# A change to a kernel

A Trainium2 kernel in raw Bass. Each change is traced through the code before it is run; then its result is given, and at the end why.

## The inputs

From the reference program:

~~~python
D_MODEL = 1024
BATCH = 1
SEQ = 256
DEPTH = 2
HEAD_DIM = 64
ROPE_THETA = 10000.0
EPS = 1e-6
Q_BLOCK = 128
A_HEADS = 4
MOBA_BLOCK = 256
MOBA_TOPK = 3
B_HEADS = 8
B_KV_HEADS = 2
WINDOW = 128
C_HEADS = 4
C_HALF = HEAD_DIM // 2
N_BRANCH = 3
D_FF = 2816
CONV_W = 3
A_W = A_HEADS * HEAD_DIM
B_QW = B_HEADS * HEAD_DIM
B_KVW = B_KV_HEADS * HEAD_DIM
C_W = C_HEADS * HEAD_DIM
IN_SIZES = (A_W, A_W, A_W, B_QW, B_KVW, B_KVW, C_W, C_W, C_W, N_BRANCH * D_MODEL)
IN_COLS = sum(IN_SIZES)
SPLIT_POINTS = tuple(np.cumsum(IN_SIZES)[:-1].tolist())
RWKV_HEADS = 8
RWKV_HEAD_DIM = 64
RWKV_WIDTH = RWKV_HEADS * RWKV_HEAD_DIM
DECAY_LORA = 64
AAA_LORA = 64
GATE_LORA = 128
RWKV_GN_EPS = 64e-5
RWKV_COLS = 3 * RWKV_WIDTH + DECAY_LORA + AAA_LORA + GATE_LORA
CONF_WIDTH = 256
CONF_CONV_WIDTH = 31
CONF_COLS = 2 * CONF_WIDTH
SHORT_WIDTH = 256
SHORT_CONV_WIDTH = 3
SHORT_COLS = 3 * SHORT_WIDTH
N_BRANCHES = 3
GATE_COLS = N_BRANCHES * D_MODEL
N_EXPERTS = 8
TOP_K = 2
def setup_inputs(seed=0):
    out = dict(first_inputs(seed))
    for name, value in second_inputs(seed + 1).items():
        if name != "x":
            out[name + "_2"] = value
    return out
def setup_inputs(seed=0):
    import zlib
    import numpy as np
    out = dict(_drawn_inputs(seed))
    spreads = {}
    factors = {'qn_a': 7.883,
     'kn_a': 8.0,
     'qn_b': 8.0,
     'kn_b': 8.0,
     'sinks': 7.046,
     'qn_c': 3.396,
     'kn_c': 3.256,
     'subln': 3.274,
     'conv_b': 4.725,
     'rwkv_w2_2': 8.0,
     'rwkv_a0_2': 5.546,
     'rwkv_k_k_2': 43.535,
     'rwkv_k_a_2': 7.489,
     'rwkv_ln_g_2': 30.483,
     'rwkv_ln_b_2': 29.517,
     'conf_dw_b_2': 5.206,
     'conf_ln_g_2': 21.696,
     'conf_ln_b_2': 23.408}
    for name, (base, spread) in spreads.items():
        noise = np.random.default_rng([zlib.crc32(name.encode()), seed]).standard_normal(out[name].shape)
        drawn = base * np.exp(spread * noise) if base else spread * noise
        out[name] = __import__('jax').numpy.asarray(drawn.astype(out[name].dtype))
    for name, factor in factors.items():
        out[name] = (out[name] * factor).astype(out[name].dtype)
    return out
~~~

## The kernel

This version passes the check below. Parts that the changes do not touch are left out, as marked.

~~~python
from contextlib import ExitStack
import numpy as np
import concourse.bass as bass
from concourse import mybir
F32 = mybir.dt.float32
F32R = mybir.dt.float32r
ALU = mybir.AluOpType
ACT = mybir.ActivationFunctionType
AX = mybir.AxisListType
P = 128
SEQ = 256
TB = SEQ // P
D = 1024
KT = D // P
# ... lines 15 to 20 left out
HD = 64
N_QK = 13
# ... lines 23 to 61 left out
BRANCHES = {"b1": [(c, b) for c in range(4) for b in (0, 1)] + [(c, 2) for c in range(4)],
# ... lines 63 to 66 left out
        self.at = [i % early if i < turnover else (i - turnover) % late for i in range(FFN)]
# ... lines 68 to 82 left out
        out.append(aside.get(u, sum(v not in aside for v in range(u)) % RING))
# ... lines 84 to 90 left out
        self.at, self.size = {}, 0
    def add(self, name, width):
        self.at[name] = (self.size, width)
# ... lines 94 to 114 left out
class Steps:
    def __init__(self, sem, known, where):
        self.sem, self.known, self.where = sem, known, where
        self.now, self.steps, self.kind, self.start = 0, {}, "once", 0
    def done(self, *key):
        self.now += 1
        self.steps[key] = (self.kind, self.now - self.start)
        return self.sem, 1
    def _value(self, kind, n, lag=0):
        if kind == "once":
            return n
        base, per = self.known.get("base", 1), self.known.get("per", 1)
# ... lines 127 to 129 left out
    def of(self, *key):
        return self.sem, self._value(*(self.steps.get(key) or self.known.get(key, ("once", 1))))
    def before(self, *key):
        return self.sem, self._value(*self.known.get(key, ("turn", 1)), lag=1)
# ... lines 134 to 138 left out
        self.kind, self.start = "turn", self.now
# ... lines 140 to 144 left out
        self.kind, self.start = "after", self.now
        self.where["turn"] = self.where["turns"]
def emit(nc, known, stream, par_d, cst_d, rows_d, x_d, out_d, n_stages):
    ctx = ExitStack()
    with ctx:
# ... lines 150 to 169 left out
        Z = sb("Z", 21504)
        z_at = nc.sbuf_base - 4 * 21504
        def rounded(name, at, width, base=None):
# ... lines 173 to 194 left out
        banks = [ctx.enter_context(nc.psum_tensor(f"bank{i}", [P, 512], F32))[:, :] for i in range(8)]
        def pr(name, i=0, n=1):
            a, _ = PAR.at[name]
            return par[:, a + i:a + i + n]
        def ct(name, i=0, n=None):
            a, w = CST.at[name]
            return cst[:, a + i:a + (w if n is None else i + n)]
        small_at = {}
        def sm(name, width):
            if name not in small_at:
                used = sum(w for _, w in small_at.values())
                assert used + width <= 512
                small_at[name] = (used, width)
            a, w = small_at[name]
            return small[:, a:a + w]
        T = steps("matmul_done")
        A = steps("scalar_done")
        V = steps("vector_done")
        G = steps("pool_done")
# ... lines 214 to 223 left out
        def home(h):
            return ring[:, h * UNIT:(h + 1) * UNIT] if h < RING else Z[:, 13312 + (h - RING) * UNIT:13312 + (h - RING + 1) * UNIT]
# ... lines 226 to 247 left out
        def cols3(i):
            return slice(i * P, (i + 1) * P)
        QK_TILES = {0: 0, 1: 1, 2: 2, 3: 3, 6: 4, 7: 5, 8: 6, 9: 7, 10: 8, 12: 9, 13: 10, 14: 11, 15: 12}
        QK_PAIRS = [(0, 2), (2, 2), (4, 2), (6, 2), (8, 1), (9, 2), (11, 2)]
        JOBS = []
        for h in range(4):
            JOBS.append(("a", h, h // 2, 64 * (h % 2), h // 2, 2 + h // 2, 64 * (h % 2), 64, h * 64))
        for h in range(8):
            JOBS.append(("b", (h // 2) + 4 * (h % 2), 2 + h // 2, 64 * (h % 2), 4 + h // 2, 8, 64 * (h % 2), 64,
                         256 + 64 * (h % 2)))
        for h in range(4):
# ... lines 259 to 281 stand in the diff
                    out.append(("rotate", PAIR_UNIT.index(k - 3)))
                if k - 2 in PAIR_UNIT:
# ... lines 284 to 297 stand in the diff
            def __call__(self, quarters):
                for _ in range(quarters):
                    n = 7 + self.pos // 4
                    if n < N_IN2:
                        self.quarter(n, self.pos % 4)
# ... lines 303 to 308 left out
        def level_fill(p, lv):
            return int((p, lv) != (1, 3)), int((p, lv) != (1, 2))
        qk = Z[:, 0:N_QK * SEQ]
        vtm = Z[:, 3328:3328 + TB * 640].rearrange("p (b n) -> p b n", b=TB)
        o = 3328 + TB * 640
# ... lines 314 to 322 stand in the diff
        squares = Z[:, o + 5760 + 3 * D:o + 5760 + 3 * D + N_QK * SEQ]
        xr = xres.rearrange("p (b n) -> p b n", b=TB)
        xk = xT.rearrange("p (k n) -> p k n", k=KT)
        yk = yT.rearrange("p (k n) -> p k n", k=KT)
        gk = gates.rearrange("p (k n) -> p k n", k=24)
# ... lines 328 to 342 left out
        rkv = Z[:, 0:3584].rearrange("p (t n) -> p t n", n=SEQ)
        r_, k_, v_ = rkv[:, 0:4, :], rkv[:, 4:8, :], rkv[:, 8:12, :]
        wa, pg = rkv[:, 12, :], rkv[:, 13, :]
        conf = Z[:, 3584:4608].rearrange("p (t n) -> p t n", n=SEQ)
        short = Z[:, 4608:6144].rearrange("p (t n) -> p t n", n=SEQ)
        a_ = Z[:, 6144:7168].rearrange("p (t n) -> p t n", n=SEQ)
        b_ = Z[:, 7168:8192].rearrange("p (t n) -> p t n", n=SEQ)
        tm = Z[:, 8192:11264].rearrange("p (x b n) -> p x b n", x=3, b=TB)
        rwo = Z[:, 11264:12288].rearrange("p (b n) -> p b n", b=TB)
        gram = Z[:, 12288:14336].rearrange("p (h n) -> p h n", h=8)
        invs = [x.rearrange("p (h n) -> p h n", h=8) for x in (Z[:, 16384:16896], v_.rearrange("p t n -> p (t n)")[:, 512:1024])]
        lev = Z[:, 16896:17408].rearrange("p (h n) -> p h n", h=8)
        tri = v_.rearrange("p t n -> p (t n)")[:, 0:512].rearrange("p (h n) -> p h n", h=8)
        off = Z[:, 17408:17920].rearrange("p (h n) -> p h n", h=8)
# ... lines 357 to 376 left out
        def grow(v, shape, axis):
            return v.unsqueeze(axis).broadcast_to(shape)
# ... lines 379 to 382 left out
        def _(sp):
# ... lines 384 to 387 left out
            for to, src, w, _, _ in sizes:
                sp.dma_start(to[:, 0:w], src[:, 0:w]).then_inc(s_head, 16)
# ... lines 390 to 392 left out
            for u in range(n_main):
# ... lines 394 to 397 left out
                if HOME[u] >= RING:
                    l = u // LAYER1 if u < MIX2_0 else int(u >= MIX2_1)
                    sp.wait_ge(*(T.of("sumsq", l, len(QK_PAIRS) - 1) if u < MIX2_0 else T.of("o", l, 3)))
                sp.dma_start(slot(u), stream[u]).then_inc(s_slot[HOME[u]], 16)
                if u == 2:
                    for to, src, w, x, sem in sizes:
                        sp.dma_start(to[:, w:x], src[:, w:x]).then_inc(sem, 16)
                if u == N_IN1:
                    for to, src, w, x, sem in sizes:
                        sp.dma_start(to[:, x:], src[:, x:]).then_inc(sem, 16)
            if n_stages == 4:
# ... lines 409 to 415 left out
                def turn(n, peeled, expert, next_expert):
# ... lines 417 to 445 left out
            if n_stages >= 3:
                sp.wait_ge(*G.of("final"))
            sp.wait_ge(s_out, 32)
        @block.tensor
        def _(pe):
            mm = nc.tensor.matmul
            def turn_block(src, tag, l, tb, ready, free=None):
                pe.wait_ge(*ready)
                for k in range(KT):
# ... lines 455 to 457 left out
                    t = nc.tensor.transpose(turn_bank(k)[:, at:at + P], src[:, tb, k * P:(k + 1) * P], ct("ident"))
                    if k % 2:
                        t.then_inc(*T.done("turned", tag, l, tb, k))
# ... lines 461 to 526 left out
            def project(l, blk, splits, u0, last_ready, bank_free=None, last_turned=None):
# ... lines 528 to 530 left out
                late = BRANCHES[blk][-1][1]
                for n, (c, b) in enumerate(BRANCHES[blk]):
                    bank = banks[4 + n % 4]
# ... lines 534 to 573 left out
            def block1(l):
# ... lines 575 to 594 left out
                for kind, n in SCHED:
                    if kind == "half":
                        half(n // 2, n % 2)
                    elif kind == "sumsq":
                        c, m = QK_PAIRS[n]
# ... lines 600 to 602 left out
                        if n >= 1:
                            pe.wait_ge(*A.of("qrms", l, n - 1))
                        mm(banks[6][:, 0:m * SEQ], ct("ones64" if c < 9 else "ones32"), squares[:, c * SEQ:(c + m) * SEQ],
                           start=True, stop=True).then_inc(*T.done("sumsq", l, n))
                    elif kind == "rotate":
                        rotate(l, n)
# ... lines 609 to 648 stand in the diff
                pe.wait_ge(*A.of("y", l, 5))
                project(l, "b1", (2, 4, 2), u0 + N_IN1, lambda: pe.wait_ge(*V.of("cnormed", l)))
                project_out(l, "b1", u0 + N_IN1 + N_PROJ)
                f0 = u0 + N_IN1 + N_PROJ + N_OUT
                first_unit(wides["f1"], "f1", l, [V.of("normed", "f1", l, tb) for tb in range(TB)], V.of("x_out", "b1", l, 1),
                           f0, *ffn_parts(0), 6)
# ... lines 655 to 672 left out
            def rotate(l, i):
                c, m = QK_PAIRS[i]
                pe.wait_ge(*V.of("qn", l, i))
                if i >= 1:
                    pe.wait_ge(*V.of("rotsin", l, i - 1))
                mm(banks[7][:, 0:m * SEQ], ct("rot64" if c < 9 else "rot32"), qk[:, c * SEQ:(c + m) * SEQ],
# ... lines 679 to 699 left out
            def rwkv(l, fill, conformer):
# ... lines 701 to 742 left out
                for p in range(TB):
# ... lines 744 to 769 left out
                    for lv in range(5):
                        inner, outer = level_fill(p, lv)
                        for g in range(2):
                            hs = range(4 * g, 4 * g + 4)
                            if lv == 0:
                                pe.wait_ge(*G.of("tri1", l, p, g))
# ... lines 776 to 778 left out
                            pe.wait_ge(*G.of("off", l, p, lv, g))
# ... lines 780 to 784 left out
                        for g in range(2):
                            hs = range(4 * g, 4 * g + 4)
                            pe.wait_ge(*(V.of("inv", l, p, lv - 1, g) if lv else G.of("first", l, p, g)))
# ... lines 788 to 800 left out
                    for cc in range(2):
# ... lines 802 to 810 left out
                        for t in range(4):
                            dst = banks[0][ch, t * P:(t + 1) * P]
# ... lines 813 to 826 left out
                        for t in range(4):
                            dst, two = banks[3][:, t * P:(t + 1) * P], slice(t * P, (t + 1) * P)
# ... lines 829 to 831 left out
                        for t in range(4):
                            dst = banks[2][ch, t * P:(t + 1) * P]
# ... lines 834 to 845 left out
            def mixer(l, u0):
# ... lines 847 to 872 left out
                def conformer(step):
                    bank = banks[4 + fill.next_unit() % 4]
# ... lines 875 to 914 left out
            if n_stages == 4:
# ... lines 916 to 937 left out
                def turn(n, peeled):
# ... lines 939 to 999 left out
                                r = nc.tensor.transpose(banks[7][:, tb * P:(tb + 1) * P], pickw[:, tb, :], ct("ident"))
# ... lines 1001 to 1019 left out
        def _(sc):
            act_ = nc.scalar.activation
            def xT_out(tag, l, gain):
                for k in (0, 1, 4, 5):
                    sc.wait_ge(*T.of("turned", tag, l, 1, k | 1))
# ... lines 1025 to 1027 left out
            def x_block_out(tb, k):
                sc.wait_ge(*T.of("turned", "f2", 1, tb, k | 1))
                at = slice(tb * P, (tb + 1) * P)
                src = turn_bank(k).rearrange("p (c n) -> p c n", c=2)[:, :, at]
                act_(xk[:, k:k + 2, at], src, ACT.Copy).then_inc(*A.done("x_block", tb, k))
            def x_hi_out(tag, l, tb, gain, dst=x_hi, ks=range(KT)):
                for k in ks:
                    at = slice(tb * P, (tb + 1) * P)
                    if k % 2 == 0:
                        sc.wait_ge(*T.of("turned", tag, l, tb, k | 1))
                    src = turn_bank(k).rearrange("p (c n) -> p c n", c=2)[:, :, at]
                    if gain:
                        act_(dst[:, k, at], src[:, k % 2, :], ACT.Copy, scale=pr(gain, k)).then_inc(*A.done("x_hi", tag, l, tb, k))
                    elif k % 2:
                        act_(dst[:, k - 1:k + 1, at], src, ACT.Copy).then_inc(*A.done("x_hi", tag, l, tb, k))
            def tokens_out(tag, l, u):
                sc.wait_ge(*T.of("unit", u))
                act_(first_tokens, banks[3], ACT.Copy).then_inc(*A.done("first_tokens", tag, l))
            def out_split(o0, n, free):
# ... lines 1047 to 1049 left out
                act_(out_hi[n], slot(o0 + n), ACT.Copy).then_inc(*A.done("hi", o0 + n))
            def sum_split(blk, l, n):
                sc.wait_ge(*V.of("merged", blk, l, 8 + n))
                at = 8 * BRANCHES[blk][0][1] + 2 * n
                act_(sum_hi[:, 2 * n:2 * n + 2, :], gk[:, at:at + 2, :], ACT.Copy).then_inc(*A.done("sum_hi", blk, l, n))
            def ffn_split(f0, n):
# ... lines 1056 to 1058 left out
                act_(part(w_hi, n), slot(f0 + n), ACT.Copy).then_inc(*A.done("hi", f0 + n))
# ... lines 1060 to 1076 left out
            def block1(l):
                u0 = l * LAYER1
                def split(n):
                    if n < N_IN1:
# ... lines 1081 to 1083 left out
                        act_(in_half(n) if n else first_hi, slot(u0 + n), ACT.Copy).then_inc(*A.done("hi", u0 + n))
# ... lines 1085 to 1095 left out
                else:
# ... lines 1097 to 1102 left out
                    for q in range(4):
                        at = slice(q * 512, (q + 1) * 512)
                        act_(first_hi[:, at], slot(u0)[:, at], ACT.Copy).then_inc(*A.done("hi", u0, q))
                    x_hi_out("b1", l, 1, f"attn_norm{l}", x1_hi)
                    split(1)
                def unit(n):
                    u = u0 + n
                    bank = banks[4 + n % 2] if n else banks[2]
                    sc.wait_ge(*(T.of("unit", u) if n else T.of("first", "b1", l)))
                    if n == 0 and l:
                        sc.wait_ge(*V.of("merged", "b1", l - 1, 11))
                    if n in (2, 8):
                        c = 0 if n == 2 else 384
                        act_(vtm[:, :, c:c + 256], bank.rearrange("p (b n) -> p b n", b=TB), ACT.Copy)\
                            .then_inc(*A.done("in1", l, n))
# ... lines 1118 to 1124 stand in the diff
                        act_(qk[:, c * SEQ:(c + 2) * SEQ], bank, ACT.Copy).then_inc(*A.done("in1", l, n))
                    else:
                        act_(gk[:, 2 * (n - 9):2 * (n - 9) + 2, :], bank.rearrange("p (b n) -> p b n", b=2), ACT.Tanh,
                             scale=0.5).then_inc(*A.done("in1", l, n))
                for kind, n in SCHED:
                    if kind == "half" and n % 2 == 0 and n:
# ... lines 1131 to 1136 left out
                    if kind == "sumsq":
                        c, m = QK_PAIRS[n]
                        if n >= 2:
                            sc.wait_ge(*V.of("qn", l, n - 2))
                        sc.wait_ge(*T.of("sumsq", l, n))
                        act_(rs[:, n % 2, 0:m * SEQ], banks[6][:, 0:m * SEQ], ACT.Sqrt, bias=sm("rms_eps", 1),
                             scale=1.0 / (HD if c < 9 else 32)).then_inc(*A.done("qrms", l, n))
                    if kind == "vb":
# ... lines 1145 to 1185 stand in the diff
                for n in range(2):
                    out_split(o0, n, None)
                sum_split("b1", l, 0)
                out_split(o0, 2, V.of("cnormed", l))
                for n in range(1, 4):
# ... lines 1191 to 1201 left out
                def evacuate(kind, j):
                    if kind == "down":
                        return
                    dst, c0 = (cg, 0) if kind == "gate" else (cv, 22)
# ... lines 1206 to 1211 left out
                    for c in range(2):
                        ch = c0 + 2 * j + c
                        act_(dst[:, j % 2, c, :], ffn_bank(kind, j)[:, c * SEQ:(c + 1) * SEQ],
                             ACT.Identity, scale=pr(f"conv_w{l}", 2 * 44 + ch), bias=pr(f"conv_b{l}", ch))\
# ... lines 1216 to 1228 left out
            def layer_norm_sum(tag, l, tb):
                sc.wait_ge(*V.of("negmean", tag, l, tb))
                sc.wait_ge(*A.last())
                act_(lnjunk, xr[:, tb, :], ACT.Square, bias=sm("negmean", 2)[:, tb:tb + 1],
                     accum_out=sm("lnsq", 2)[:, tb:tb + 1]).then_inc(*A.done("lnsq", tag, l, tb))
# ... lines 1234 to 1242 left out
            def mixer(l, u0):
# ... lines 1244 to 1246 left out
                def split(n):
# ... lines 1248 to 1250 left out
                    act_(part(mix_hi, n), slot(u0 + n), ACT.Copy).then_inc(*A.done("hi", u0 + n))
# ... lines 1252 to 1261 left out
                def unit(n):
                    u = u0 + n
                    bank = banks[4 + n % 4] if n else banks[2]
# ... lines 1265 to 1270 left out
                    if n < 7:
                        for c in range(2):
                            act_(rkv[:, 2 * n + c, :], bank[:, c * SEQ:(c + 1) * SEQ], ACT.Identity,
                                 scale=sm(f"omu{l}", 14)[:, 2 * n + c:2 * n + c + 1]).then_inc(*A.done("unshift", l, n))
                    elif n == 8:
                        act_(conf[:, 2:4, :], bv, ACT.Sigmoid).then_inc(*A.done("in2", l, n))
                    elif n < 12:
                        dst = conf[:, 0:2, :] if n == 7 else short[:, 2 * (n - 9):2 * (n - 9) + 2, :]
                        act_(dst, bv, ACT.Copy).then_inc(*A.done("in2", l, n))
# ... lines 1280 to 1294 left out
                for x, dst, bias in ((0, t0, f"w0{l}"), (1, aa, f"a0{l}")):
                    sc.wait_ge(*T.of("lora", l, x))
                    for t in range(4):
                        act_(dst[:, t, :], banks[2 * x + t // 2][:, (t % 2) * SEQ:(t % 2 + 1) * SEQ], ACT.Sigmoid,
                             bias=pr(bias, t)).then_inc(*A.done("sig" if x == 0 else "aa", l))
                for t in range(4):
                    act_(t3[:, t, :], k_[:, t, :], ACT.Square, scale=pr(f"k_k{l}", t)).then_inc(*A.done("kksq", l))
# ... lines 1302 to 1305 left out
                act_(flat(ep), flat(t1), ACT.Exp, scale=-KAPPA).then_inc(*A.done("ep", l))
                sc.wait_ge(*G.of("cumex", l))
                act_(flat(t2), flat(t2), ACT.Exp, scale=-KAPPA).then_inc(*A.done("ex", l))
                sc.wait_ge(*A.of("ep", l))
                act_(flat(t1), flat(t1), ACT.Exp, scale=KAPPA).then_inc(*A.done("en", l))
                fill(START_FILL[2])
                for n, x in enumerate((2, 2, 0, 0, 1, 1)):
                    sc.wait_ge(*T.of("tm", l, n))
                    act_(tm[:, x, n % 2, :], banks[2 + n % 2], ACT.Copy).then_inc(*A.done("tm", l, n))
                fill(START_FILL[3])
                for p in range(TB):
                    fill(GRAM_FILL)
                    for lv in range(5):
                        for g in range(2):
# ... lines 1320 to 1322 left out
                            act_(lev[:, hs, :], got, ACT.Copy).then_inc(*A.done("lev", l, p, lv, g))
                        if p and lv == 2:
                            sc.wait_ge(*V.of("confcent", l))
                            act_(conf[:, 0:2, :], ctmp, ACT.Square).then_inc(*A.done("confsq", l))
# ... lines 1327 to 1331 left out
                    if p:
                        sc.wait_ge(*V.of("confn", l))
                        for i in range(2):
                            act_(yk[:, 4 + i, :], ctmp[:, i, :], ACT.Silu, scale=pr(f"conf_g{l}", i),
                                 bias=pr(f"conf_lb{l}", i)).then_inc(*A.done("confy", l))
                    for cc in range(2):
# ... lines 1338 to 1340 left out
                        act_(xs[ch, :], banks[0][ch, :], ACT.Copy).then_inc(*A.done("xs", l, c))
                        fill(sum(CHUNK_FILL[:2]))
                        sc.wait_ge(*T.of("o", l, c))
                        act_(rwo[ch, p, :], banks[2][ch, :], ACT.Copy).then_inc(*A.done("o", l, c))
# ... lines 1345 to 1376 left out
            if n_stages == 4:
# ... lines 1378 to 1382 left out
                for tb in range(TB):
                    act_(sm("wexp", 16)[:, 8 * tb:8 * tb + 8], sm("logit", 16)[:, 8 * tb:8 * tb + 8], ACT.Exp,
                         bias=sm("negtop", 2)[:, tb:tb + 1]).then_inc(*A.done("wexp"))
# ... lines 1386 to 1390 left out
                def turn(n, peeled):
# ... lines 1392 to 1450 left out
        def _(ve):
# ... lines 1452 to 1462 left out
            def x_block_out(tb, k):
                ve.wait_ge(*T.of("turned", "f2", 1, tb, k | 1))
# ... lines 1465 to 1520 left out
            def rms_apply(tag, l, tb):
                ve.wait_ge(*G.of("rstd", tag, l, tb))
# ... lines 1523 to 1571 left out
            def block1(l):
# ... lines 1573 to 1607 left out
                def lambda_sums():
# ... lines 1609 to 1616 left out
                    v.tensor_scalar(sm("negsink", 8), pr(f"sinks{l}", 0, 8), -1.0, None, ALU.mult).then_inc(*V.done("negsink", l))
                    v.tensor_scalar(sm("sublnk", 1), pr(f"subln{l}", 0), 1.0 - lam_init, None, ALU.mult)\
                        .then_inc(*V.done("sublnk", l))
                def neg_lambda():
                    ve.wait_ge(*A.of("lamexp", l))
                    v.scalar_tensor_tensor(out=sm("neglam", 1), in0=sm("lamexp", 2)[:, 1:2], scalar=-lam_init,
                                           in1=sm("lamexp", 2)[:, 0:1], op0=ALU.add, op1=ALU.subtract)\
                        .then_inc(*V.done("neglam", l))
                def qk_norm(i):
                    c, m = QK_PAIRS[i]
                    w, dim = m * SEQ, HD if c < 9 else 32
                    b = i % 2
                    ve.wait_ge(*A.of("qrms", l, i))
                    v.reciprocal(rs[:, b, 0:w], rs[:, b, 0:w]).then_inc(*V.done("qrstd", l, i))
                    own()
                    for j in range(m):
                        q = qk[:, (c + j) * SEQ:(c + j + 1) * SEQ]
                        v.scalar_tensor_tensor(out=q, in0=q, scalar=pr(f"q_gain{l}", c + j),
                                               in1=rs[:, b, j * SEQ:(j + 1) * SEQ], op0=ALU.mult, op1=ALU.mult)\
                            .then_inc(*V.done("qn", l, i))
                def qk_rot(i):
                    c, m = QK_PAIRS[i]
                    w, dim = m * SEQ, "64" if c < 9 else "32"
                    ve.wait_ge(*T.of("rotated", l, i))
                    if i >= 2:
                        ve.wait_ge(*G.of("roped", l, i - 2))
                    v.tensor_tensor(halves(rot[:, i % 2, 0:w]), halves(banks[7][:, 0:w]),
                                    grow(ct("sin" + dim), [P, m, SEQ], 1), ALU.mult)\
                        .then_inc(*V.done("rotsin", l, i))
                for kind, n in SCHED:
# ... lines 1647 to 1651 left out
                            ve.wait_ge(s_const, 16)
                        qk_norm(n)
                    if kind == "vb":
                        lambda_sums()
                    if kind == "rotate":
# ... lines 1657 to 1682 stand in the diff
                        ve.wait_ge(*A.of("exp", l, n))
                        if br == "b":
                            v.tensor_tensor(rsm, rsm, se, ALU.add).then_inc(*V.done("den", l, n))
# ... lines 1686 to 1702 stand in the diff
                own()
                for i in range(2):
                    ve.wait_ge(*A.of("csquare", l, i))
                    v.scalar_tensor_tensor(out=yk[:, 6 + i, :], in0=yk[:, 6 + i, :], scalar=sm("sublnk", 1),
                                           in1=rs[:, 0, i * SEQ:(i + 1) * SEQ], op0=ALU.mult, op1=ALU.mult)\
# ... lines 1708 to 1721 left out
                def second_split(i):
                    if i:
                        for q in ((0, 1) if i == 4 else (i + 1,) if i < 3 else ()):
                            at = slice(q * 512, (q + 1) * 512)
# ... lines 1726 to 1729 left out
                def evacuate(kind, j):
                    if kind == "down":
                        return
                    dst, c0 = (cg, 0) if kind == "gate" else (cv, 22)
                    ve.wait_ge(*A.of("tap2", kind, l, j))
                    bank = ffn_bank(kind, j)
# ... lines 1736 to 1758 left out
            def layer_norm(tag, l, out_key, ready, add, lo=None):
# ... lines 1760 to 1778 left out
                def scale(tb):
                    ve.wait_ge(*G.of("lnrstd", tag, l, tb))
# ... lines 1781 to 1809 left out
            def add_rows(tb, half, total):
                d = xr[:, tb, half * 512:(half + 1) * 512]
                return v.scalar_tensor_tensor(out=d, in0=d, scalar=ALPHA, in1=banks[2 * tb + half], op0=ALU.mult, op1=ALU.add,
                                              accum_out=total)
            def mixer(l, u0):
# ... lines 1815 to 1838 left out
                def shift(n):
                    ve.wait_ge(*A.of("unshift", l, n))
                    bank = banks[4 + n % 4] if n else banks[2]
# ... lines 1842 to 1852 left out
                for t in range(4):
                    v.tensor_scalar(kk[:, t, :], k_[:, t, :], pr(f"k_k{l}", t), None, ALU.mult).then_inc(*V.done("kkr", l))
# ... lines 1855 to 1868 left out
                v.tensor_tensor(flat(a_), flat(kk), flat(t2), ALU.mult).then_inc(*V.done("at", l))
# ... lines 1870 to 1881 left out
                ve.wait_ge(*G.of("cumex", l))
# ... lines 1883 to 1886 left out
                v.tensor_tensor(flat(k_), flat(k_), flat(t1), ALU.mult).then_inc(*V.done("kt", l))
# ... lines 1888 to 2066 left out
            if n_stages == 4:
# ... lines 2068 to 2160 left out
                def turn(n, peeled):
# ... lines 2162 to 2235 left out
        def _(po):
# ... lines 2237 to 2246 left out
            def block1(l):
                rms("b1", l)
                def roped(i):
# ... lines 2250 to 2256 left out
                    g.tensor_tensor(q, q, rot[:, i % 2, 0:w], ALU.add).then_inc(*G.done("roped", l, i))
# ... lines 2258 to 2274 left out
            def mixer(l, u0):
# ... lines 2276 to 2279 left out
                def masked(p, lv, gg):
# ... lines 2281 to 2332 left out
def constants():
# ... lines 2334 to 2340 left out
    for dim in (64, 32):
        half = dim // 2
        rot = np.zeros((P, P), f)
# ... lines 2344 to 2389 left out
def lay_out(x):
    stream, par = np.empty((N_UNITS, P, UNIT), np.float32), {}
    at = [0]
# ... lines 2393 to 2397 left out
        for kind, j in ffn_order():
# ... lines 2399 to 2401 left out
        for kind, j in moe_order():
            put(down[j:j + 1] if kind == "down" else pair[j, int(kind == "far")][None])
    for l in range(DEPTH):
# ... lines 2405 to 2419 left out
        par[f"sinks{l}"] = np.tile(x["sinks"][l].reshape(1, 8), (P, 1))
# ... lines 2421 to 2461 left out
~~~

## The check

Each version is built for the chip and then run in the instruction-level simulator with its race detector on. The run must end, and the outputs must be finite and agree with the reference within bounds. A version can fail by a data race, a semaphore race, a deadlock, NaN or inf, wrong values, a read of memory that it has not written, or a refusal by the build. The simulator fills memory that was never written with NaN and refuses most reads of bytes that still belong to an earlier tile.

## Change 1, to the kernel above

~~~diff
--- before.py
+++ after.py
@@ -259,23 +259,28 @@
             for c in range(2):
                 JOBS.append((f"c{c}", h, 6 + h // 2, 64 * (h % 2), 9 + h // 2, 11 + h // 2, 64 * (h % 2) + 32 * c, 32,
                              384 + h * 64))
+        PAIRS = [(JOBS[2 * t], JOBS[2 * t + 1]) for t in range(len(JOBS) // 2)]
+        N_PAIRS = len(PAIRS)
         PAIR_UNIT = [0, 1, 3, 4, 5, 6, 7]
         PAIR_OF = {c + j: i for i, (c, m) in enumerate(QK_PAIRS) for j in range(m)}
         FIRST_STEP, VB_AT = 9, 7
         def attention_schedule():
-            out, steps_left = [], list(range(len(JOBS) + 3))
-            def step():
-                if not steps_left:
+            out, steps_left = [], list(range(N_PAIRS + 3))
+            def step(halves_done):
+                t = N_PAIRS + 3 - len(steps_left)
+                if not steps_left or halves_done < 1 + 7 * t // 4:
                     return
-                t = steps_left.pop(0)
-                if t < len(JOBS):
+                steps_left.pop(0)
+                if t < N_PAIRS:
                     out.append(("score", t))
-                if 1 <= t <= len(JOBS):
+                if 1 <= t <= N_PAIRS:
                     out.append(("norm", t - 1))
-                if 2 <= t <= len(JOBS) + 1:
+                if 2 <= t <= N_PAIRS + 1:
                     out.append(("turn", t - 2))
                 if 3 <= t:
                     out.append(("value", t - 3))
+                if not steps_left:
+                    out.append(("csquare", 0))
             for k in range(N_IN1):
                 out.append(("half", 2 * k))
                 if k - 3 in PAIR_UNIT:
@@ -284,14 +289,23 @@
                     out.append(("sumsq", PAIR_UNIT.index(k - 2)))
                 if k == VB_AT:
                     out.append(("vb", 0))
-                if k >= FIRST_STEP:
-                    step()
+                step(2 * (k - FIRST_STEP) + 1)
                 out.append(("half", 2 * k + 1))
-                if k >= FIRST_STEP:
-                    step()
+                step(2 * (k - FIRST_STEP) + 2)
             assert not steps_left
             return out
         SCHED = attention_schedule()
+        def br_pairs(t):
+            return PAIRS[t][0][0] in "ab"
+        def score_banks(t):
+            return (banks[0:2], banks[6:8])[t % 2]
+        def turned_to(t):
+            return t % 2 if br_pairs(t) else t // 2 % 2
+        def values_in(t):
+            return [t] if br_pairs(t) else [t - 1, t] if t % 2 else []
+        def turned_before(t):
+            own = t - t % 2 if not br_pairs(t) else t
+            return [u for u in range(own) if values_in(u) and turned_to(u) == turned_to(t)][-1:]
         class Filler:
             def __init__(self, quarter, whole):
                 self.quarter, self.whole, self.pos = quarter, whole, 0
@@ -314,9 +328,10 @@
         sq = Z[:, o:o + 1024].rearrange("p (b n) -> p b n", b=2)
         rs = Z[:, o + 1024:o + 2048].rearrange("p (b n) -> p b n", b=2)
         rot = Z[:, o + 2048:o + 3072].rearrange("p (b n) -> p b n", b=2)
-        msk = Z[:, o + 3072:o + 3072 + 2 * 384].rearrange("p (b n) -> p b n", b=2)
-        prob = Z[:, o + 3840:o + 3840 + 3 * 384].rearrange("p (b n) -> p b n", b=3)
-        probT = Z[:, o + 4992:o + 4992 + 2 * 384].rearrange("p (b n) -> p b n", b=2)
+        prob = Z[:, o + 3072:o + 3072 + 6 * 384].rearrange("p (b j n) -> p b j n", b=3, j=2)
+        vb_rows = Z[:, o + 3072:o + 3072 + SEQ]
+        probTs = [Z[:, at:at + 2 * 384] for at in (12416, o)]
+        cs = rot[:, 0, :]
         wides = {"b1": Z[:, 13440:13440 + 2 * D].rearrange("p (b n) -> p b n", b=TB),
                  "f1": Z[:, o + 5760:o + 5760 + 2 * D].rearrange("p (b n) -> p b n", b=TB)}
         junk = Z[:, o + 5760 + 2 * D:o + 5760 + 3 * D]
@@ -609,40 +624,51 @@
                     elif kind == "vb":
                         pe.wait_ge(*A.of("in1", l, 5))
                         for tb in range(TB):
-                            r = nc.tensor.transpose(banks[3][:, tb * P:(tb + 1) * P], msk[:, 0, tb * P:(tb + 1) * P], ct("ident"))
+                            r = nc.tensor.transpose(banks[3][:, tb * P:(tb + 1) * P], vb_rows[:, tb * P:(tb + 1) * P], ct("ident"))
                         r.then_inc(*T.done("vb", l))
                     elif kind == "score":
-                        br, h, ot, ob, qt, kt, base, kk_, vc = JOBS[n]
-                        pe.wait_ge(*G.of("roped", l, max(PAIR_OF[qt], PAIR_OF[kt])))
+                        pe.wait_ge(*G.of("roped", l, max(PAIR_OF[job[i]] for job in PAIRS[n] for i in (4, 5))))
                         if n >= 2:
                             pe.wait_ge(*V.of("masked", l, n - 2))
-                        q = qk[base:base + kk_, qt * SEQ:(qt + 1) * SEQ]
-                        k = qk[base:base + kk_, kt * SEQ:(kt + 1) * SEQ]
-                        mm(banks[n % 2][:, 0:128], q[:, 0:128], k[:, 0:128], start=True, stop=True)
-                        mm(banks[n % 2][:, 128:384], q[:, 128:256], k, start=True, stop=True)\
-                            .then_inc(*T.done("score", l, n))
-                    elif kind == "turn" and JOBS[n][0] != "c0":
+                        elif n == 1:
+                            pe.wait_ge(*A.of("qrms", l, len(QK_PAIRS) - 1))
+                            pe.wait_ge(*V.of("rotsin", l, len(QK_PAIRS) - 1))
+                        for late in range(2):
+                            for bank, (br, h, ot, ob, qt, kt, base, kk_, vc) in zip(score_banks(n), PAIRS[n]):
+                                q = qk[base:base + kk_, qt * SEQ:(qt + 1) * SEQ]
+                                k = qk[base:base + kk_, kt * SEQ:(kt + 1) * SEQ]
+                                if late:
+                                    mm(bank[:, 128:384], q[:, 128:256], k, start=True, stop=True).then_inc(*T.done("score", l, n))
+                                else:
+                                    mm(bank[:, 0:128], q[:, 0:128], k[:, 0:128], start=True, stop=True)
+                    elif kind == "turn":
                         pe.wait_ge(*V.of("prob", l, n))
                         if n >= 1:
-                            m = n - 1 if JOBS[n - 1][0] != "c0" else n - 2
-                            pe.wait_ge(*A.of("probT", l, m))
-                        for i in range(3):
-                            r = nc.tensor.transpose(banks[2][:, i * P:(i + 1) * P], prob[:, n % 3, cols3(i)], ct("ident"))
+                            pe.wait_ge(*A.of("probT", l, n - 1))
+                        for j in ((0, 1) if br_pairs(n) else (1,)):
+                            for i in range(3):
+                                at = 3 * j + i if br_pairs(n) else i
+                                r = nc.tensor.transpose(banks[2 + at // 4][:, (at // 4) * SEQ + (at % 4) * P:(at // 4) * SEQ + (at % 4 + 1) * P],
+                                                        prob[:, n % 3, j, cols3(i)], ct("ident"))
                         r.then_inc(*T.done("turnp", l, n))
-                    elif kind == "value" and JOBS[n][0] != "c0":
-                        br, h, ot, ob, qt, kt, base, kk_, vc = JOBS[n]
+                    elif kind == "value" and values_in(n):
                         pe.wait_ge(*A.of("probT", l, n))
-                        if ob == 0 and ot >= 1:
-                            pe.wait_ge(*A.of("y", l, ot - 1))
-                        dst = banks[3][ob:ob + HD, 0:SEQ]
-                        mm(dst, vtm[:, 0, vc:vc + HD], probT[:, n % 2, 0:256], start=True, stop=False)
-                        mm(dst[:, 128:256], vtm[:, 1, vc:vc + HD], probT[:, n % 2, 256:384], start=False, stop=True)\
-                            .then_inc(*T.done("value", l, n))
+                        if n >= 1:
+                            pe.wait_ge(*A.of("y", l, PAIRS[n - 1][0][2] if br_pairs(n) else PAIRS[n][0][2] - 1))
+                        for late in range(2):
+                            for j in range(2):
+                                br, h, ot, ob, qt, kt, base, kk_, vc = PAIRS[n][j] if br_pairs(n) else PAIRS[n - 1 + j][1]
+                                dst, turned = banks[3][ob:ob + HD, 0:SEQ], probTs[turned_to(n)][:, j * 384:(j + 1) * 384]
+                                if late:
+                                    mm(dst[:, 128:256], vtm[:, 1, vc:vc + HD], turned[:, 256:384], start=False, stop=True)\
+                                        .then_inc(*T.done("value", l, n))
+                                else:
+                                    mm(dst, vtm[:, 0, vc:vc + HD], turned[:, 0:256], start=True, stop=False)
                 for i in range(2):
                     pe.wait_ge(*A.of("csquare", l, i))
                     if i == 0:
-                        pe.wait_ge(*V.of("masked", l, len(JOBS) - 1))
-                    r = mm(banks[0][:, i * SEQ:(i + 1) * SEQ], ct("ones64"), sq[:, 0, i * SEQ:(i + 1) * SEQ],
+                        pe.wait_ge(*V.of("masked", l, N_PAIRS - 1))
+                    r = mm(banks[0][:, i * SEQ:(i + 1) * SEQ], ct("ones64"), cs[:, i * SEQ:(i + 1) * SEQ],
                            start=True, stop=True)
                 r.then_inc(*T.done("csum", l))
                 pe.wait_ge(*A.of("in1", l, N_IN1 - 1))
@@ -1118,7 +1144,7 @@
                     elif n == 5:
                         act_(qk[:, 8 * SEQ:9 * SEQ], bank[:, 0:SEQ], ACT.Copy).then_inc(*A.done("q8", l))
                         act_(squares[:, 8 * SEQ:9 * SEQ], bank[:, 0:SEQ], ACT.Square).then_inc(*A.done("square", l, 8))
-                        act_(msk[:, 0, 0:SEQ], bank[:, SEQ:2 * SEQ], ACT.Copy).then_inc(*A.done("in1", l, n))
+                        act_(vb_rows, bank[:, SEQ:2 * SEQ], ACT.Copy).then_inc(*A.done("in1", l, n))
                     elif n < 9:
                         c = QK_TILES[2 * n]
                         act_(squares[:, c * SEQ:(c + 2) * SEQ], bank, ACT.Square).then_inc(*A.done("square", l, c + 1))
@@ -1145,41 +1171,44 @@
                         sc.wait_ge(*T.of("vb", l))
                         act_(vtm[:, :, 256:384], banks[3][:, 0:SEQ].rearrange("p (b n) -> p b n", b=TB), ACT.Copy)\
                             .then_inc(*A.done("vb", l))
+                    if kind == "csquare":
+                        for i in range(2):
+                            sc.wait_ge(*A.of("y", l, 6 + i))
+                            act_(cs[:, i * SEQ:(i + 1) * SEQ], yk[:, 6 + i, :], ACT.Square).then_inc(*A.done("csquare", l, i))
                     if kind not in ("score", "turn", "value"):
                         continue
-                    br = JOBS[n][0]
+                    br = PAIRS[n][0][0]
                     scale = 32 ** -0.5 if br[0] == "c" else HD ** -0.5
                     if kind == "score":
                         if n == 0:
                             sc.wait_ge(*V.of("lamsum", l))
                             act_(sm("lamexp", 2), sm("lamsum", 2), ACT.Exp).then_inc(*A.done("lamexp", l))
                         sc.wait_ge(*V.of("negmax", l, n))
-                        if n >= 3:
-                            if JOBS[n - 3][0] != "c0":
-                                sc.wait_ge(*T.of("turnp", l, n - 3))
-                            else:
-                                sc.wait_ge(*V.of("prob", l, n - 2))
-                        for i, s in enumerate((slice(0, 128), slice(128, 384))):
-                            act_(prob[:, n % 3, s], msk[:, n % 2, s], ACT.Exp, bias=sm(f"negmax{n % 2}", 2)[:, i:i + 1],
-                                 scale=scale, accum_out=sm(f"rowsum{n % 2}", 2)[:, i:i + 1])\
-                                .then_inc(*A.done("exp", l, n))
+                        nm, rsm, se = sm(f"negmax{n % 2}", 4), sm(f"rowsum{n % 2}", 4), sm(f"sinkexp{n % 2}", 4)
+                        for j in range(2):
+                            for i, s in enumerate((slice(0, 128), slice(128, 384))):
+                                at = 2 * j + i
+                                act_(prob[:, n % 3, j, s], prob[:, n % 3, j, s], ACT.Exp, bias=nm[:, at:at + 1],
+                                     scale=scale, accum_out=rsm[:, at:at + 1]).then_inc(*A.done("exp", l, n))
                         if br == "b":
-                            act_(sm(f"sinkexp{n % 2}", 2), sm(f"negmax{n % 2}", 2), ACT.Exp,
-                                 bias=pr(f"sinks{l}", JOBS[n][1])).then_inc(*A.done("exp", l, n))
-                    elif kind == "turn" and br != "c0":
+                            for j in range(2):
+                                act_(se[:, 2 * j:2 * j + 2], nm[:, 2 * j:2 * j + 2], ACT.Exp,
+                                     bias=pr(f"sinks{l}", PAIRS[n][j][1])).then_inc(*A.done("exp", l, n))
+                    elif kind == "turn":
                         sc.wait_ge(*T.of("turnp", l, n))
-                        m = [i for i in range(n - 1) if JOBS[i][0] != "c0" and i % 2 == n % 2]
-                        if m:
-                            sc.wait_ge(*T.of("value", l, m[-1]))
-                        act_(probT[:, n % 2, :], banks[2][:, 0:384], ACT.Copy).then_inc(*A.done("probT", l, n))
-                    elif kind == "value" and br != "c0" and JOBS[n][3] == 64:
-                        ot = JOBS[n][2]
+                        for u in turned_before(n):
+                            sc.wait_ge(*T.of("value", l, u))
+                        to = probTs[turned_to(n)]
+                        if br_pairs(n):
+                            act_(to[:, 0:512], banks[2], ACT.Copy).then_inc(*A.done("probT", l, n))
+                            act_(to[:, 512:768], banks[3][:, SEQ:2 * SEQ], ACT.Copy).then_inc(*A.done("probT", l, n))
+                        else:
+                            act_(to[:, (n % 2) * 384:(n % 2 + 1) * 384], banks[2][:, 0:384], ACT.Copy).then_inc(*A.done("probT", l, n))
+                    elif kind == "value" and values_in(n):
+                        ot = PAIRS[n][0][2]
                         sc.wait_ge(*T.of("value", l, n))
                         act_(yk[:, ot, :], banks[3][:, 0:SEQ], ACT.Copy).then_inc(*A.done("y", l, ot))
                 unit(N_IN1 - 1)
-                for i in range(2):
-                    sc.wait_ge(*A.of("y", l, 6 + i))
-                    act_(sq[:, 0, i * SEQ:(i + 1) * SEQ], yk[:, 6 + i, :], ACT.Square).then_inc(*A.done("csquare", l, i))
                 sc.wait_ge(*T.of("csum", l))
                 act_(rs[:, 0, :], banks[0], ACT.Sqrt, bias=sm("rms_eps", 1), scale=1.0 / HD).then_inc(*A.done("crms", l))
                 o0 = u0 + N_IN1 + N_PROJ
@@ -1657,26 +1686,29 @@
                         qk_rot(n)
                     if kind not in ("score", "norm"):
                         continue
-                    br, h = JOBS[n][0], JOBS[n][1]
+                    br = PAIRS[n][0][0]
                     scale = 32 ** -0.5 if br[0] == "c" else HD ** -0.5
-                    nm, rsm, se = sm(f"negmax{n % 2}", 2), sm(f"rowsum{n % 2}", 2), sm(f"sinkexp{n % 2}", 2)
+                    nm, rsm, se = sm(f"negmax{n % 2}", 4), sm(f"rowsum{n % 2}", 4), sm(f"sinkexp{n % 2}", 4)
+                    blocks = (slice(0, 128), slice(128, 384))
                     if kind == "score":
                         mask = ct("window" if br == "b" else "causal")
                         own()
                         ve.wait_ge(*T.of("score", l, n))
-                        if n >= 2:
-                            ve.wait_ge(*A.of("exp", l, n - 2))
-                            ve.wait_ge(*V.of("prob", l, n - 2))
-                        for i, s in enumerate((slice(0, 128), slice(128, 384))):
-                            v.tensor_tensor_reduce(out=msk[:, n % 2, s], in0=banks[n % 2][:, s], in1=mask[:, s], scale=1.0,
-                                                   scalar=-3.0e38, op0=ALU.add, op1=ALU.max,
-                                                   accum_out=sm("rowmax", 2)[:, i:i + 1]).then_inc(*V.done("masked", l, n))
+                        if n >= 3:
+                            ve.wait_ge(*T.of("turnp", l, n - 3))
+                        for j in range(2):
+                            for i, s in enumerate(blocks):
+                                v.tensor_tensor_reduce(out=prob[:, n % 3, j, s], in0=score_banks(n)[j][:, s], in1=mask[:, s], scale=1.0,
+                                                       scalar=-3.0e38, op0=ALU.add, op1=ALU.max,
+                                                       accum_out=sm("rowmax", 4)[:, 2 * j + i:2 * j + i + 1]).then_inc(*V.done("masked", l, n))
                         own()
                         if br == "b":
-                            v.tensor_scalar(nm, sm("rowmax", 2), -scale, sm("negsink", 8)[:, h:h + 1], ALU.mult, ALU.min)\
+                            sinks = sm("negsink", 8).rearrange("p (a h) -> p a h", a=2)[:, :, PAIRS[n][0][1]]
+                            v.scalar_tensor_tensor(out=nm.rearrange("p (j i) -> p j i", j=2), in0=sm("rowmax", 4).rearrange("p (j i) -> p j i", j=2),
+                                                   scalar=-scale, in1=grow(sinks, [P, 2, 2], 2), op0=ALU.mult, op1=ALU.min)\
                                 .then_inc(*V.done("negmax", l, n))
                         else:
-                            v.tensor_scalar(nm, sm("rowmax", 2), -scale, None, ALU.mult).then_inc(*V.done("negmax", l, n))
+                            v.tensor_scalar(nm, sm("rowmax", 4), -scale, None, ALU.mult).then_inc(*V.done("negmax", l, n))
                     elif kind == "norm":
                         if n == 0:
                             neg_lambda()
@@ -1686,17 +1718,20 @@
                             own()
                         v.reciprocal(rsm, rsm).then_inc(*V.done("rden", l, n))
                         own()
-                        if br == "c1":
-                            v.tensor_scalar(rsm, rsm, sm("neglam", 1), None, ALU.mult).then_inc(*V.done("rlam", l, n))
+                        if br[0] == "c":
+                            v.tensor_scalar(rsm[:, 2:4], rsm[:, 2:4], sm("neglam", 1), None, ALU.mult).then_inc(*V.done("rlam", l, n))
+                        for i, s in enumerate(blocks):
+                            v.tensor_scalar(prob[:, n % 3, 0, s], prob[:, n % 3, 0, s], rsm[:, i:i + 1], None, ALU.mult)\
+                                .then_inc(*V.done("prob", l, n))
+                        if br[0] == "c":
                             own()
-                        for i, s in enumerate((slice(0, 128), slice(128, 384))):
-                            pb = prob[:, n % 3, s]
-                            if br == "c1":
-                                v.scalar_tensor_tensor(out=pb, in0=pb, scalar=rsm[:, i:i + 1],
-                                                       in1=prob[:, (n - 1) % 3, s], op0=ALU.mult, op1=ALU.add)\
-                                    .then_inc(*V.done("prob", l, n))
+                        for i, s in enumerate(blocks):
+                            pb = prob[:, n % 3, 1, s]
+                            if br[0] == "c":
+                                v.scalar_tensor_tensor(out=pb, in0=pb, scalar=rsm[:, 2 + i:3 + i], in1=prob[:, n % 3, 0, s],
+                                                       op0=ALU.mult, op1=ALU.add).then_inc(*V.done("prob", l, n))
                             else:
-                                v.tensor_scalar(pb, pb, rsm[:, i:i + 1], None, ALU.mult).then_inc(*V.done("prob", l, n))
+                                v.tensor_scalar(pb, pb, rsm[:, 2 + i:3 + i], None, ALU.mult).then_inc(*V.done("prob", l, n))
                         own()
                 ve.wait_ge(*A.of("crms", l))
                 v.reciprocal(rs[:, 0, :], rs[:, 0, :]).then_inc(*V.done("crstd", l))
~~~

### Trace

1. The hunks, in order.
 - Schedule: 20 jobs become `PAIRS`; `step(halves_done)` is paced by `1 + 7 * t // 4`; a `csquare` entry is appended.
 - Helpers `br_pairs`, `score_banks` (banks 0:2 or 6:8), `turned_to`, `values_in`, `turned_before`.
 - Z layout: `msk` removed, `prob` becomes 3 x 2 x 384, `vb_rows` overlays it, `probTs` at 12416 and `o`, `cs` is `rot[:, 0, :]`.
 - PE: vb, score, turn and value per pair; new waits at `n == 1` on `qrms` and `rotsin`; csum reads `cs`.
 - ACT: unit 5 writes `vb_rows`; csquare moves into the loop; exp runs in place; the turn copy is split between banks 2 and 3.
 - DVE: scores go into `prob`, `rowmax`, `negmax` and `rowsum` are 4 wide, and sinks are read through a broadcast view.
 - DVE norm: per pair, with the c branch combining its two halves.

2. Pairs. JOBS has 4 a, 8 b and 2 x 4 c entries, 20 in all, so `N_PAIRS` is 10. Pairs 0-1 are a, 2-5 are b, 6-9 are c. The b heads are `(h // 2) + 4 * (h % 2)`, so pair 2 holds heads 0 and 4 and pair 5 holds 3 and 7. The view `negsink` as `(a h)` with a=2, column `PAIRS[n][0][1]`, gives exactly heads h and h+4. That closes the sink indexing: [P,2] grown at axis 2 to [P,2,2] matches `(j i)`.

3. Schedule by hand. `steps_left` has 13 entries and t is 13 minus its length. Thresholds for t=0..12 are 1, 2, 4, 6, 8, 9, 11, 13, 15, 16, 18, 20, 22. At k=8 the second call passes 0, below 1, so nothing is emitted. At k=9, `step(1)` emits score 0. After half 19, `step(2)` meets 2 >= 2 and emits score 1 and norm 0, still inside k=9. Gate units write `gk` from n=9 in pairs of 24 tiles, which makes 12 of them, so `N_IN1` reads as 21; at k=20 the argument reaches 24, and t=12 goes out at 22. `assert not steps_left` holds.

4. Where do the norm and rotation entries fall? `PAIR_UNIT = [0, 1, 3, 4, 5, 6, 7]`. Sumsq entries use k - 2, so they fall at k = 2, 3, 5, 6, 7, 8, 9. Rotate entries use k - 3, so they fall at k = 3, 4, 6, 7, 8, 9, 10. Sumsq 6 is at k=9 before `step(1)`. Rotate 6 is at k=10, after half 20 and so after both steps of k=9.

5. PE order around score 1 is then: half 18, rotate 5, sumsq 6, score 0, half 19, score 1, half 20, rotate 6. Score 0 needs `roped` for tiles 0 and 2, so for QK pair 1. Score 1 has qt=1 and kt=3, also pair 1. Those waits close, since rotate 1 stands at k=4.

6. Score 1 uses `score_banks(1) = banks[6:8]`, the banks of sumsq and rotation. The new guard is
 `pe.wait_ge(*A.of("qrms", l, len(QK_PAIRS) - 1))` and `pe.wait_ge(*V.of("rotsin", l, len(QK_PAIRS) - 1))`, index 6 in both.
 Qrms 6 follows sumsq 6, which PE has already issued. On ACT, qrms 6 waits for `qn` 4 and `sumsq` 6, both with earlier PE entries. This wait is met.

7. Can `rotsin` 6 be met? It is incremented only in `qk_rot(6)`, which DVE calls at the rotate entry of the same SCHED, after `ve.wait_ge(*T.of("rotated", l, i))`. That increment belongs to the matmul into `banks[7]` in `rotate(l, 6)`, which PE reaches at `elif kind == "rotate": rotate(l, n)`, at k=10. PE stands at the wait in score 1, at k=9. PE would have to pass score 1 before issuing the matmul that score 1 waits for.

8. Is the wait perhaps a smaller number? `of` returns the value recorded for the key `("rotsin", l, 6)`, from `steps` or from `known`, and `done` counts every vector increment up to that one. DVE is in order too: at norm 0, at rotate 6 or before, it cannot reach the count without executing `qk_rot(6)`. A value of 1 would need the key to be absent, but `qk_rot` records it for i=6 with `V.done("rotsin", l, i)`. The wait is real.

9. Could the hardware pull rotate 6 ahead? The Trainium skill's TensorE page says that only LDWEIGHTS is pulled ahead and that matmuls stay in program order. Besides, the wait sits in the stream before the rotation, whose own wait on `qn` comes after it. The cycle PE score 1 -> DVE rotsin 6 -> PE rotate 6 -> PE score 1 closes in layer 0.

10. Did the first cycle exist before? The old score waited only for `roped` of its own tiles and `masked`, with banks `n % 2`, so it never asked for rotation 6. The cycle comes from the added wait and from banks 6 and 7 being used at t=1, while `FIRST_STEP` remains 9.

11. Remaining places, briefly. `o` is 3328 + 1280 = 4608. `prob` covers 7680 to 9984, below the previous end 10368. `probTs` cover 12416-13184, inside `junk` (12416-13440), and 4608-5376, inside `sq`. `cs` is 6656-7168, in `rot`. No overlap of `prob` with `rs` (5632-6656) or `rot` is found.

12. Turn for a and b pairs: at = 0..5, at // 4 gives bank 2 columns 0-511 and then bank 3 columns 256-511. ACT copies 512 and 256 columns into `to`, which totals 768, the width of `probTs`. Value writes bank 3 columns 0:256, disjoint from the turned columns. The two head halves write partitions 0 and 64, different quadrants, so by the skill's PSUM page a first matmul of one does not clear the other's bits.

13. In-place reuse of `prob[n % 3]` waits for `turnp` n-3; c pairs copy only j=1, after adding j=0. For `values_in`, pairs 7 and 9 carry the c values of two heads each, using both halves of `probTs`. These close but lie beyond the stop.

14. `sm` growth is 2 columns each for seven names, 14 of 512; the total is in left-out lines.

15. Weighing: the build sees legal shapes in the printed lines, and races, if any, would need accesses after score 1. The unsatisfiable wait is met on every schedule in the first layer, in the attention part. The forecast is a deadlock, with PE held at score 1 on `rotsin` 6.

Verdict before the run: it deadlocks (chance of passing: 3 in 100).

### Result

The version deadlocked.

~~~text
DeadlockException: Deadlock detected!
simulate(): machine quiescent with 42 timeline(s) still parked — deadlock:
  core 0 I-110: parked on SemWait { wait: SyncWait { sync_type: semaphore, id: 100, ant_name: Some("matmul_done"), wait_mode: sem_ge_imm, wait_value: Some(39), wait_reg: None }, receive_overhead_ns: 0 }
  core 0 I-13708: parked on SemWait { wait: SyncWait { sync_type: semaphore, id: 102, ant_name: Some("vector_done"), wait_mode: sem_ge_imm, wait_value: Some(80), wait_reg: None }, receive_overhead_ns: 8 }
  core 0 I-16030: parked on SemWait { wait: SyncWait { sync_type: semaphore, id: 100, ant_name: Some("matmul_done"), wait_mode: sem_ge_imm, wait_value: Some(37), wait_reg: None }, receive_overhead_ns: 7 }
[cut]
~~~

## Trying a fix

Steps 6 to 9 found it: the `vector_done` wait for 80 fits ACT's wait for `negmax` 1, behind PE's `rotsin` wait at score 1, and the `matmul_done` waits are likely behind it too. `FIRST_STEP = 9` is the fault. With 10, rotate 6 precedes score 0, and the guard on `banks[6:8]` stays whole.

~~~diff
--- before.py
+++ after.py
@@ -264,5 +264,5 @@
         PAIR_UNIT = [0, 1, 3, 4, 5, 6, 7]
         PAIR_OF = {c + j: i for i, (c, m) in enumerate(QK_PAIRS) for j in range(m)}
-        FIRST_STEP, VB_AT = 9, 7
+        FIRST_STEP, VB_AT = 10, 7
         def attention_schedule():
             out, steps_left = [], list(range(N_PAIRS + 3))
~~~

At k=10 the order is half 20, rotate 6, score 0, half 21, score 1, so `rotsin` 6 no longer depends on anything after score 1. The last call, at k=20, passes 22, exactly the threshold of t=12, so `assert not steps_left` holds. The three `prob` slots, both `probTs` and the `y` waits recount as ordered. What remains is risk in left-out lines: other uses of `junk`, and the total of `sm`. Chance of passing: 88 in 100.

The patched version failed with a data race.

~~~text
PsumBankConflict: PSUM bank conflict (core 0): Activation READ(bank3) and the earlier PE WRITE(bank3) both use PSUM bank 3, partitions 0-31, and nothing orders them: the earlier instruction is PE instruction #691 and engine Activation is only synchronized with PE instructions through #688. Two engines may not access one 2048-byte PSUM bank within the same 32-partition quadrant at the same time, reads included and whether or not their bytes overlap (here partitions 0-63 on PE and 0-127 on Activation): the bank is one single-ported RAM per partition and the hardware does not arbitrate. On trn2 the NEFF runs to completion and NRT reports TRAINIUM_NC_ERROR_TYPE_PSUM_COLLISION (NRT_EXEC_COMPLETED_WITH_ERR, code 1004), a colliding read can return corrupted data and a colliding Activation or DVE write is mostly dropped; measured for every pairing of a PE write, an Activation read or write and a DVE read or write in one block, clean across quadrants and across banks. Order the two with a semaphore wait, or put them on different banks. (neuron-cc's scheduler fences such pairs, in a pass conco
~~~

### A second try, on top of the first

The deadlock is gone; a race it hid now shows. In one step PE issues turn n, then value n - 1. The ACT read of `banks[3]` is the copy of columns 256:512 in turn n, which waits for `turnp` n but not for value n - 1. If #688 is its last transpose, value n - 1 is #689 to #692, and #691 is the late matmul on partitions 0-63. That value waits for `probT` n - 1 and `y` n - 2, neither covering the copy. Disjoint columns do not help, as the skill's PSUM page guards bank and quadrant. The mirror slip: turn n + 1 waits for `probT` n, while the `y` copy of value n - 1 follows it. With the turned columns left in `banks[3]`, one repair is both waits, for a and b turns only: value 5 waiting for `probT` 6 would close a cycle with `turned_before(6)`.

~~~diff
--- before.py
+++ after.py
@@ -646,4 +646,6 @@
                         if n >= 1:
                             pe.wait_ge(*A.of("probT", l, n - 1))
+                        if n >= 2 and br_pairs(n):
+                            pe.wait_ge(*A.of("y", l, PAIRS[n - 2][0][2]))
                         for j in ((0, 1) if br_pairs(n) else (1,)):
                             for i in range(3):
@@ -653,5 +655,5 @@
                         r.then_inc(*T.done("turnp", l, n))
                     elif kind == "value" and values_in(n):
-                        pe.wait_ge(*A.of("probT", l, n))
+                        pe.wait_ge(*A.of("probT", l, n + 1 if n + 1 < N_PAIRS and br_pairs(n + 1) else n))
                         if n >= 1:
                             pe.wait_ge(*A.of("y", l, PAIRS[n - 1][0][2] if br_pairs(n) else PAIRS[n][0][2] - 1))
~~~

Every use of `banks[3]` by a and b pairs now alternates: turn n, its copy, value n - 1, its `y` copy, turn n + 1. No cycle arises: the copy of turn n + 1 needs value n - 1, issued earlier, and `y` n - 2 needs value n - 2, also earlier. Pair 5 keeps its own `probT`, and c turns touch only `banks[2]`. Other banks recount clean; overlaps of `probTs` with buffers on left-out lines remain the risk. Chance of passing: 87 in 100.

The patched version passed the check.

The run confirms the pair of patches together, in the simulator; the patched version was not run on a chip. It cures both faults: `FIRST_STEP` was tested alone and removed the deadlock, while neither `banks[3]` wait was tested alone. Value n - 1 loses its overlap with the copy of turn n. The `y` wait also holds four transposes that touch only `banks[2]`. The printed lines show no further place to mend.

## Why change 1 failed

The rule comes from the code: a wait can never be met when its increment depends on an instruction that stands behind the wait on the same engine. `pe.wait_ge(*V.of("rotsin", l, len(QK_PAIRS) - 1))` stands before the rotation it depends on. Before the change, scores used `banks[n % 2]` and needed no such wait. Which engine waits at 80 is not named; by the count of vector increments it is ACT's wait for `negmax` 1, which DVE cannot reach either.

The second fault has a rule of its own: two engines must be ordered on one PSUM bank and quadrant, whatever columns they touch. The Trainium skill's PSUM page gives it, and the conflict report agrees. The old turns wrote `banks[2]` alone. The change put turned columns into `banks[3]` beside the values and kept waits that order neither the values after the turn copy nor the next turn after the `y` copy.

A chip would hang at the deadlock too: the Trainium skill's TensorE page keeps matmuls in program order, and its debugging page names unsatisfiable waits as a cause of hangs. Not run on a chip.

The trace in hindsight. The forecast was right. One clause of step 10 is false: the old scores of the c jobs did ask for rotation 6, since their k tiles 11 and 12 lie in QK pair 6 and they waited for `roped` 6. The first of them, job 12, came at k=15, after rotate 6 at k=10, so no cycle arose, and the step's conclusion stands. Steps 3, 4 and 7 decided it. DVE is in fact held already at score 1, before norm 0, which closes the same cycle. Step 3's `N_IN1` of 21 was inferred from the 24 `gk` tiles, and step 14's total rested on left-out lines.

Step 12 noted only that bank 3's columns are disjoint, which does not clear PE writing values while ACT copies turned columns. The first run stopped before that point; the first try's run reported the conflict, and the patched version, which orders both sides of it, passed.

To carry over. When a change adds a wait on a shared PSUM bank's last user and repaces the schedule, place the wait and the instruction that leads to its increment on the same engine's entry list, and check that the producer comes first at the first trips. When it gives a bank a second use, order every pair of engines on that bank and quadrant, disjoint columns included.
